# A change to a kernel

A Trainium2 kernel in Tile. Each change is traced through the code before it is run; then its result is given, and at the end why.

## The inputs

From the reference program:

~~~python
D_MODEL = 1024
BATCH = 1
SEQ = 1024
DEPTH = 1
DEC_BATCH = 8
DEC_SEQ = 4
PAST_LEN = 8192
PAGE_SIZE = 128
A_WIDTH = D_MODEL // 2
A_GROUPS = 4
A_GROUP_DIM = A_WIDTH // A_GROUPS
CHUNK = 128
B_HEADS = 8
HEAD_DIM = 64
B_WIDTH = B_HEADS * HEAD_DIM
KV_HEADS = 2
GQA = B_HEADS // KV_HEADS
BLOCK = 64
N_SELECT = 16
WINDOW = 512
CMP_HIDDEN = HEAD_DIM
N_KV_SLOTS = 6
N_PAGED_SLOTS = 4
QBLOCK = 128
D_FF = ((8 * D_MODEL // 3) + 127) // 128 * 128
CONV_W = 3
EPS = 1e-6
NEG = -1e30
FORCE_SCORE = 1e4
PAD_POS = -(2 ** 30)
KV_COLS = N_KV_SLOTS * KV_HEADS * HEAD_DIM
IN_COLS = 2 * A_WIDTH + B_WIDTH + KV_COLS + 3 * B_HEADS + 2 * D_MODEL
SPLIT_IDX = (2 * A_WIDTH, 2 * A_WIDTH + B_WIDTH, 2 * A_WIDTH + B_WIDTH + KV_COLS,
             2 * A_WIDTH + B_WIDTH + KV_COLS + 3 * B_HEADS)
kernel_name = "hybrid_gmlp_nsa_convffn_adaln_step"
~~~

The reference program's inputs, by name, type and shape:

~~~text
x_prompt: float32 [1, 1024, 1024]
x_sample: float32 [8, 4, 1024]
cache_kv: float32 [1, 640, 128, 4, 2, 64]
state_kv_win: float32 [1, 8, 512, 2, 2, 64]
state_ffn_conv: float32 [1, 8, 2, 5632]
page_table: int32 [8, 64]
c_prompt: float32 [1, 1024]
c_sample: float32 [8, 1024]
w_ada: float32 [1, 1024, 6144]
b_ada: float32 [1, 6144]
g_norm1: float32 [1, 1024]
w_in: float32 [1, 1024, 4376]
ln_v_g: float32 [1, 512]
ln_v_b: float32 [1, 512]
w_spatial: float32 [1, 4, 128, 128]
b_spatial: float32 [1, 4, 128]
cmp_pe: float32 [1, 2, 64, 64]
cmp_w1: float32 [1, 2, 64, 64, 64]
cmp_b1: float32 [1, 2, 64]
cmp_w2: float32 [1, 2, 64, 64]
cmp_b2: float32 [1, 2, 64]
w_branch_a: float32 [1, 512, 1024]
w_branch_b: float32 [1, 512, 1024]
w_out: float32 [1, 1024, 1024]
g_norm2: float32 [1, 1024]
w_up: float32 [1, 1024, 5632]
w_conv: float32 [1, 3, 5632]
b_conv: float32 [1, 5632]
w_down: float32 [1, 2816, 1024]
g_final: float32 [1024]
~~~

## The kernel

This version passes the check below. Parts that the changes do not touch are left out, as marked.

~~~python
from contextlib import ExitStack
import concourse.bass as bass
import concourse.tile as tile
from concourse import mybir
F32 = mybir.dt.float32
F32R = mybir.dt.float32r
BF = mybir.dt.bfloat16
I32 = mybir.dt.int32
AF = mybir.ActivationFunctionType
OP = mybir.AluOpType
AX = mybir.AxisListType
PSUM = bass.MemoryType.PSUM
R = 1056
NP = 1024
CH = ((0, 384), (384, 768), (768, 1056))
HR, HB = 528, 264
EPS = 1e-6
NEG = -1e30
AHEAD = 2
S2, S3 = 4, 2
EARLY = 8
TILES = (4, 5, 1, 6, 0, 7, 2, 3)
YP = (0, 1, 3, 5, 7), (2, 5)
VD = (0, 2, 4, 6, 8)
SCALE = {1: "dppd", 2: "ppddppdd"}
THIRD = (0, 1)
class TP:
    count = 0
    def __init__(self, pool):
        self.pool = pool
    def __call__(self, shape, dt=F32, tag=None, bufs=None):
        TP.count += 1
        kw = {"name": f"t{TP.count}"}
        if tag is not None:
            kw["tag"] = tag
            kw["bufs"] = bufs
        return self.pool.tile(shape, dt, **kw)
    def release(self):
        self.pool.release()
def step_kernel(tc, A):
    nc = tc.nc
    sync, act, dve, pool, pe = nc.sync, nc.scalar, nc.vector, nc.gpsimd, nc.tensor
    def mm(out, lhsT, rhs, start, stop):
        return pe.matmul(out, lhsT, rhs, start=start, stop=stop)
    def behind(ins):
        queue = ExitStack()
        for i in ins:
            queue.enter_context(tc.issue_after(i.ins))
        return queue
    def new_pool(name, side=None):
        kw = {} if side is None else {"side": side}
        return TP(tc.alloc_tile_pool(name=name, bufs=1, reuse_waits="tile", **kw))
    dram = TP(tc.alloc_tile_pool(name="dram", bufs=1, space=bass.MemoryType.DRAM))
    def psum_pool(n):
        return TP(tc.alloc_tile_pool(name=f"psum{n}", bufs=1, reuse_waits="tile", space=PSUM))
    psum = psum_pool(0)
    def pA():
        return psum([128, 512], F32, "A", 4)
    def pT():
        return psum([128, 512], F32, "T", 2)
    def pU():
        return psum([128, 512], F32, "U", 2)
    def pD():
        return psum([128, 2, 512], F32, "D", 2)
    def pM():
        return psum([128, 512], F32, "M", 4)
    C = new_pool("consts")
    C2 = new_pool("consts2", "right")
    S = new_pool("slots")
    NS = 24
    def slot(dt=F32):
        return S([128, R], dt, "S", NS)
# ... lines 73 to 106 left out
    def part(shift, mask):
        a = tmpi([128, 1], I32)
        dve.tensor_scalar(a, pi, shift, mask, op0=OP.logical_shift_right, op1=OP.bitwise_and)
        f = tmpi([128, 1])
        dve.tensor_copy(f, a)
        return f
    def col(shift, mask, n=128):
        a = tmpi([128, n], I32)
        dve.tensor_scalar(a, ci[:, 0:n], shift, mask, op0=OP.logical_shift_right, op1=OP.bitwise_and)
        f = tmpi([128, n])
        dve.tensor_copy(f, a)
        return f
# ... lines 119 to 158 left out
    W = new_pool("weights", "right")
    wq, RAWS = sync, 4
    R1 = new_pool("r1", "right")
    R0 = new_pool("r0")
    hblk = R1([32, 2, 64])
    pool.memset(hblk, 1.0)
    pool.affine_select(out=hblk, in_=hblk, pattern=[[-16, 2], [0, 64]], compare_op=OP.is_ge,
                       fill=0.0, base=0, channel_multiplier=1)
    pool.affine_select(out=hblk, in_=hblk, pattern=[[16, 2], [0, 64]], compare_op=OP.is_ge,
                       fill=0.0, base=15, channel_multiplier=-1)
    cT = R0([128, 8, 9])
    sync.dma_start(cT, A["cT"])
    X = R0([128, 8, R])
    xs = [X[:, k] for k in range(8)]
    def x_load(c):
        a, b = CH[c]
        for k in (0, 4):
            sync.dma_start(X[:, k:k + 4, a:b], A["xT"][k:k + 4, :, a:b].rearrange("k p r -> p k r"))
    x_load(0)
    bada = C2([128, 48])
    act.dma_start(bada, A["b_ada"])
# ... lines 180 to 182 left out
    dve.memset(sc, 0.0)
    th = R0([128, 8, 9])
    act.activation(th, cT, AF.Tanh, scale=0.5)
    dve.tensor_scalar(th, th, 0.5, 0.5, op0=OP.mult, op1=OP.add)
    dve.tensor_tensor(sc[:, :, 0:9], th, cT, op=OP.mult)
    mod = C([128, 48, 9])
    WP = 524
    def ada_load(ch, raw, per, queue):
        tiles = []
        for p0 in range(0, 8, per):
            t = raw()
            queue.dma_start(t, A["w_ada"][ch][:, p0 * 512:(p0 + per) * 512])
            tiles.append(t)
        return tiles
    def ada_chunk(ch, tiles, per, own, bank, bank2):
        ps = bank()
        for h in range(2):
            for g in range(4):
                k = 4 * h + g
                mm(ps[32 * g:32 * g + 32], sc[:, k], tiles[k // per][:, (k % per) * 512:(k % per + 1) * 512],
                   h == 0, h == 1)
        modev = own()
        yield act.copy(modev, ps)
        pt = bank2()
        v = pt[:, 0:64].rearrange("p (f c) -> p f c", c=16)
        for f in range(4):
            mm(v[:, f, 0:9], modev[:, f * 128:(f + 1) * 128], rep[:, 0:9], True, True)
        dve.tensor_tensor(mod[:, ch * 4:ch * 4 + 4], v[:, :, 0:9],
                          bada[:, ch * 4:ch * 4 + 4, None].to_broadcast([128, 4, 9]), op=OP.add)
    def mod_scale(which, norm, f=0, n=8):
        m = C([128, n, 9])
        dve.tensor_scalar(m, mod[:, which * 8 + f:which * 8 + f + n], 1.0, None, op0=OP.add)
        dve.tensor_tensor(m, m, g123[:, norm, f:f + n, None].to_broadcast([128, n, 9]), op=OP.mult)
        return m
    def row_sums(pv, ts):
        w = ts[0].shape[1]
        for i in range(-(-w // 128)):
            n = min(128, w - 128 * i)
            for k, t in enumerate(ts):
                m = mm(pv[0:n, i:i + 1], t[:, 128 * i:128 * i + n], ones, k == 0, k == len(ts) - 1)
        return m
    def rstd_rows(acc, a, b, pv=None):
        w = b - a
        m1 = None
        if pv is None:
            pv = pT()
            m1 = row_sums(pv, [acc])
        nt = -(-w // 128)
        v = C([128, 4], F32, "rs", 3)
        dve.memset(v, 1.0)
        full = w // 128
        dve.tensor_scalar(v[:, 0:full], pv[:, 0:full], 1.0 / 1024, EPS, op0=OP.mult, op1=OP.add)
        if full < nt:
            n = w - 128 * full
            dve.tensor_scalar(v[0:n, full:nt], pv[0:n, full:nt], 1.0 / 1024, EPS, op0=OP.mult, op1=OP.add)
        y = newton_rsqrt(v, 4)
        pr = pU()
        for i in range(nt):
            n = min(128, w - 128 * i)
            m2 = pe.transpose(pr[:, 128 * i:128 * i + n], y[0:n, i:i + 1].to_broadcast([n, 128]), ident[0:n, 0:n])
        return pr[:, 0:w], m1, m2
    def newton_rsqrt(v, n):
        y = C([128, n], F32, f"rs_y{n}", 3)
        t = C([128, n], F32, f"rs_t{n}", 3)
        act.activation(t, v, AF.Sqrt)
        dve.reciprocal(y, t)
        dve.tensor_tensor(t, y, y, op=OP.mult)
        dve.tensor_tensor(t, t, v, op=OP.mult)
        dve.tensor_scalar(t, t, -0.5, 1.5, op0=OP.mult, op1=OP.add)
        dve.tensor_tensor(y, y, t, op=OP.mult)
        return y
    def modulate(t, f, scale, shift, a, b, eng=dve):
        e = min(b, NP) - a
        act.activation(t[:, 0:e], t[:, 0:e], AF.Identity, scale=scale[:, f, 0:1], bias=shift[:, f, 0:1])
        if b > NP:
            ts = t[:, e:b - a].rearrange("p (b t) -> p b t", t=4)
            eng.tensor_tensor(ts, ts, scale[:, f, 1:9, None].to_broadcast([128, 8, 4]), op=OP.mult)
            eng.tensor_tensor(ts, ts, shift[:, f, 1:9, None].to_broadcast([128, 8, 4]), op=OP.add)
    def split(t, hi, lo):
        act.copy(hi, t)
        dve.tensor_tensor(lo, t, hi.bitcast(F32), op=OP.subtract)
    RB = R0([128, R])
    def x_stats(c):
        a, b = CH[c]
        sq = [R0([128, 384], F32, "sq", 8)[:, 0:b - a] for k in range(8)]
        for k in range(8):
            act.activation(sq[k], xs[k][:, a:b], AF.Square)
            if k:
                dve.tensor_tensor(sq[0], sq[0], sq[k], op=OP.add)
        pv = pT()
        row_sums(pv, sq[0:1])
        act.copy(RB[:, a:b], rstd_rows(None, a, b, pv)[0])
    def x_mult(c):
        a, b = CH[c]
        for k in range(8):
            (pool if k % 3 == 2 else dve).tensor_tensor(xs[k][:, a:b], xs[k][:, a:b], RB[:, a:b], op=OP.mult)
    def wload(src, n):
        raw = W([128, WP], F32, "raw", RAWS)[:, 0:n]
        wq.dma_start(raw, src)
        hi = W([128, WP], F32R, "hi", 4)[:, 0:n]
        lo = W([128, WP], F32R, "lo", 4)[:, 0:n]
        split(raw, hi, lo)
        return hi, lo
    def rows_weights(ch):
        return [wload(A["w_rows"][ch][:, p0 * 262:(p0 + 2) * 262], 524) for p0 in range(0, 8, 2)]
    half = lambda: slot()[:, 0:1024]
    early = {ch: ada_load(ch, half, 2, sync) for ch in (0, 2, 1, 3)}
    wr = rows_weights(2)
    x_load(1)
    x_load(2)
    x_stats(0)
    x_mult(0)
    for ch in (0, 2, 1, 3):
        for _ in ada_chunk(ch, early[ch], 2, lambda: slot()[:, 0:512], pU, pT):
            pass
    ptab = C2([8, 64], I32)
    act.dma_start(ptab, A["pt"])
    dve.tensor_scalar(ptab, ptab, 0, 639, op0=OP.max, op1=OP.min)
    w1s = [slot() for _ in range(4)]
    for i in range(4):
        sync.dma_start(w1s[i][:, 0:1024], A["w1"][:, i * 8:(i + 1) * 8].rearrange("p d c -> p (d c)"))
    pec = R1([128, 32, 2])
    act.dma_start(pec, A["pe"])
    w2 = C2([128, 2, 64])
    dve.memset(w2, 0.0)
    for s in range(2):
        act.dma_start(w2[64 * s:64 * s + 64, s], A["w2"][64 * s:64 * s + 64])
    b1 = C2([128, 1])
    act.dma_start(b1, A["b1"])
    b2k = C2([128, 1])
    for h in range(2):
        act.dma_start(b2k[64 * h:64 * h + 64], A["b2"][0:64])
    b2v = C2([128, 2, 64])
    act.dma_start(b2v, bass.AP(tensor=A["b2"].tensor, offset=A["b2"].offset + 64, ap=[[0, 128], [0, 2], [1, 64]]))
    wq = act
    A1 = [mod_scale(1, 0, f, 4) for f in (0, 4)]
    B1 = mod[:, 0:8]
    hh = [slot(F32R) for _ in range(8)]
    hl = [slot(F32R) for _ in range(8)]
    def h_tile(k, a, b):
        t = xs[k][:, a:b]
        e = min(b, NP) - a
        if k % 3 == 1:
            act.activation(t[:, 0:e], t[:, 0:e], AF.Identity, scale=A1[k // 4][:, k % 4, 0:1], bias=B1[:, k, 0:1])
        else:
            dve.tensor_scalar(t[:, 0:e], t[:, 0:e], A1[k // 4][:, k % 4, 0:1], B1[:, k, 0:1], op0=OP.mult, op1=OP.add)
        if b > NP:
            ts = t[:, e:b - a].rearrange("p (b t) -> p b t", t=4)
            dve.tensor_tensor(ts, ts, A1[k // 4][:, k % 4, 1:9, None].to_broadcast([128, 8, 4]), op=OP.mult)
            dve.tensor_tensor(ts, ts, B1[:, k, 1:9, None].to_broadcast([128, 8, 4]), op=OP.add)
        hi = act.copy(hh[k][:, a:b], t)
        return hi, (pool if k % 3 == 2 else dve).tensor_tensor(hl[k][:, a:b], t, hh[k][:, a:b].bitcast(F32),
                                                                 op=OP.subtract)
    def weights_t(src, K):
        hi, lo = [], []
        for p0 in range(0, K, 4):
            n = min(4, K - p0)
            a, b = wload(src[:, p0 * 128:(p0 + n) * 128], n * 128)
            for i in range(n):
                hi.append(a[:, i * 128:(i + 1) * 128])
                lo.append(b[:, i * 128:(i + 1) * 128])
        return hi, lo
    def products(w, xh, xl, a, b, evac, behind=(), bank=pA):
        ps = bank()[:, 0:b - a]
        K = len(xh)
        for k in reversed(range(K)):
            with ExitStack() as queue:
                for step, ins in behind:
                    if K - 1 - k >= step:
                        queue.enter_context(tc.issue_after(ins.ins))
                mm(ps, w[0][k], xh[k][:, a:b], k == K - 1, False)
                mm(ps, w[0][k], xl[k][:, a:b], False, False)
                mm(ps, w[1][k], xh[k][:, a:b], False, k == 0)
        evac(a, b, ps)
    def dense(src, K, xh, xl, evac, load_weights=weights_t):
        w = load_weights(src, K)
        for a, b in CH:
            products(w, xh, xl, a, b, evac)
    def after(t):
        dve.tensor_copy(t[0:1, 0:1], G[0:1, 6, 12:13])
        return t
    G = C2([128, 9, 24])
    vs_new = C2([128, 256])
    dve.memset(vs_new, 0.0)
    def rows(ch, steps=[(tt, k) for tt in range(9) for k in range(8)]):
        hi, lo = [], []
        for a, b in wr:
            for i in range(2):
                hi.append(a[:, i * 262:(i + 1) * 262])
                lo.append(b[:, i * 262:(i + 1) * 262])
        banks = {}
        for tt, k in steps:
            n = 128 if tt < 8 else 32
            c0 = tt * 128
            x0 = min(c0, R - 128)
            if k == 0:
                banks[tt] = pA()[:, 0:262]
            ps = banks[tt]
            mm(ps, hh[k][:, x0:x0 + 128], hi[k], k == 0, False)
            mm(ps, hh[k][:, x0:x0 + 128], lo[k], False, False)
            mm(ps, hl[k][:, x0:x0 + 128], hi[k], False, k == 7)
            if k < 7:
                continue
            ps = ps[c0 - x0:128]
            dve.tensor_copy(G[0:n, tt, 6 * ch:6 * ch + 6], ps[:, 256:262])
            if ch < 2:
                if ch == 0 and tt in VD:
                    dve.tensor_copy(vn[tt][:, ch * 256:(ch + 1) * 256], ps[:, 0:256])
                else:
                    act.copy(vn[tt][:, ch * 256:(ch + 1) * 256], ps[:, 0:256])
                if ch == 1:
                    act.activation(vn[tt], vn[tt], AF.Gelu_apprx_tanh)
                continue
            rk = R1([128, 256], F32, "rk", 3)[0:n]
            act.copy(rk, ps[:, 0:256])
            pool.dma_start(A["o_rows"][ch - 2][c0:c0 + n], rk)
            if ch == 3:
                if tt == 8:
                    dve.tensor_copy(vs_new[0:32], rk)
                continue
            if tt < 8:
                v = rk.rearrange("p (s h e d) -> p s h e d", s=2, h=2, e=2)
                for be in range(2):
                    for dh in range(2):
                        (dve if dh else pool).tensor_copy(
                            xb[64 * dh:64 * dh + 64, :, :, 2 * tt + be, :].rearrange("p d s h -> p s h d"),
                            v[64 * be:64 * be + 64, :, :, dh, :])
    LATE = 9
    KC, VC = slot(), slot()
    kc_of = lambda b: KC[:, b * 128:(b + 1) * 128]
    vc_of = lambda b: VC[:, b * 128:(b + 1) * 128]
    def w1(d, s):
        return w1s[d // 8][:, (d % 8) * 128 + 64 * s:(d % 8) * 128 + 64 * s + 64]
    b1t = C2([128, 1])
    pages, starts, freed = ([], []), [], {}
    def load_pages(items, after=None, share=(1, 4, 6), depth=2):
        for n in range(0, len(items), 4):
            i = items[n][2]
            own = len(starts) % 8 in share
            queue, kind = (act, mybir.EngineType.Activation) if own else (sync, mybir.EngineType.SP)
            before = pages[own]
            def load():
                return nc.values_load_multi_w_load_instructions(
                    ptab[i // 64:i // 64 + 1, i % 64:i % 64 + 4], engines=[kind],
                    min_val=0, max_val=639, skip_runtime_bounds_check_because="the table was clamped on chip")[1]
            with ExitStack() as order:
                if len(before) >= depth:
                    order.enter_context(tc.issue_after(before[-depth].ins))
                if own and after is not None:
                    order.enter_context(tc.issue_after(after.ins))
                rs = load()
            for (dst, src, _), r in zip(items[n:n + 4], rs):
                d = queue.dma_start(dst, src[bass.ds(r, 1)].rearrange("g p c -> p (g c)"))
            before.append(d)
# ... lines 437 to 439 left out
    def compress_load(n):
        b, half = n // 2, n % 2
        home = "b" if n >= LATE and n % 2 else "a"
        st = (R2B if home == "b" else PG)([128, 32, 256], F32, "st", 1)
        load_pages([(st[:, i], A["pcmp"], b * 64 + half * 32 + i) for i in range(32)], freed.get(home),
                   () if n == 5 else (1, 4, 6))
        paged[n] = st, home
    def compress(n):
        if n not in paged:
            compress_load(n)
        st, home = paged.pop(n)
        ps = pU()
        for d in range(32):
            for s in range(2):
                m = mm(ps[64 * s:64 * s + 64, 0:128], w1(d, s),
                       st[:, :, s * 128 + 4 * d:s * 128 + 4 * d + 4], d == 0, d == 31)
            if d == 0 and hidden:
                compress_end(m)
        return n, ps, home
    def compress_act(n, ps, home):
        g = PG([128, 2, 64], F32, "g", 1)
        freed[home] = act.activation(g.rearrange("p h n -> p n h"), ps[:, 0:128].rearrange("p (n h) -> p n h", h=2),
                                     AF.Gelu_apprx_tanh, bias=b1t)
        hidden.append((n, g))
    def compress_end(m=None):
        n, g = hidden.pop()
        b, half = n // 2, n % 2
        q0 = 64 * half
        pt = (pT if n >= 14 else pU)()
        with behind([m] if m else []):
            for h in range(2):
                mm(pt[64 * h:64 * h + 64, 0:64], w2[:, 0], g[:, h], True, True)
            for h in range(2):
                mm(pt[q0:q0 + 64, 64 + 64 * h:128 + 64 * h], g[:, h], w2[:, 1], True, True)
        with tc.high_priority() if n >= 14 else ExitStack():
            dve.tensor_scalar(kc_of(b)[:, 64 * half:64 * half + 64], pt[:, 0:64], b2k, None, op0=OP.add)
            dve.tensor_tensor(vc_of(b)[q0:q0 + 64], pt[q0:q0 + 64, 64:192],
                              b2v[q0:q0 + 64].rearrange("p h d -> p (h d)"), op=OP.add)
    last = []
    xc = R1([128, 32, 2, 33])
    xb = xc[:, :, :, 0:32].rearrange("p d s (n h) -> p d s n h", h=2)
    pool.tensor_copy(xc[:, :, :, 32], pec)
    for c in range(3):
        with behind(last):
            for k in range(8):
                last = h_tile(k, *CH[c])
        if c < 2:
            x_stats(c + 1)
            x_mult(c + 1)
        rows(2, [(tt, k) for h in (range(4), range(4, 8)) for tt in range(3 * c, 3 * c + 3) for k in h])
    R0.release()
    PG = new_pool("pages")
    with behind(last):
        wr = rows_weights(3)
    rows(3)
    wr = rows_weights(0)
    first = compress(0)
    kcb = C2([128, 2, 16])
    dve.memset(kcb, 0.0)
    vcb = C2([128, 4, 128])
    dve.memset(vcb, 0.0)
    ps = pU()
    for d in range(32):
        for s in range(2):
            mm(ps[64 * s:64 * s + 64, 0:33], w1(d, s), xc[:, d, s], d == 0, d == 31)
    dve.tensor_tensor(b1t, ps[:, 32:33], b1, op=OP.add)
    gp = R1([128, 32])
    act.activation(gp.rearrange("p (h n) -> p n h", h=2), ps[:, 0:32].rearrange("p (n h) -> p n h", h=2),
                   AF.Gelu_apprx_tanh, bias=b1t)
    pt = pT()
    for h in range(2):
        mm(pt[64 * h:64 * h + 64, 0:16], w2[0:64, 0], gp[0:64, 16 * h:16 * h + 16], True, True)
    for h in range(2):
        dve.tensor_scalar(kcb[64 * h:64 * h + 64, h], pt[64 * h:64 * h + 64, 0:16],
                          b2k[64 * h:64 * h + 64], None, op0=OP.add)
    pt = pT()
    mm(pt[0:32, 0:64], gp[64:128], w2[64:128, 1], True, True)
    vt = R1([32, 64])
    dve.tensor_tensor(vt, pt[0:32, 0:64], b2v[0:32, 0], op=OP.add)
    for j in range(4):
        dve.tensor_tensor(vcb[32 * j:32 * j + 32, j].rearrange("p (h d) -> p h d", h=2),
                          vt[:, None, :].to_broadcast([32, 2, 64]), hblk, op=OP.mult)
    compress_act(*first)
    R1.release()
    RV = new_pool("rv", "right")
    RV2 = new_pool("rv2", "right")
    vn = [RV([128, 512]) for _ in range(8)] + [RV([32, 512])]
    lng = after(RV2([128, 512], F32, "sg", 2))
    lnb = after(RV2([128, 512], F32, "sg", 2))
    sync.dma_start(lng, bass.AP(tensor=A["ln"].tensor, offset=A["ln"].offset, ap=[[0, 128], [1, 512]]))
    sync.dma_start(lnb, bass.AP(tensor=A["ln"].tensor, offset=A["ln"].offset + 512, ap=[[0, 128], [1, 512]]))
    wspf = after(RV2([128, 512]))
    wsp = wspf.rearrange("p (g t) -> p g t", g=4)
    sync.dma_start(wsp, A["wspT"])
    pool.affine_select(out=wsp, in_=wsp, pattern=[[0, 4], [1, 128]], compare_op=OP.is_ge,
                       fill=0.0, base=0, channel_multiplier=-1)
    bspf = after(RV2([128, 512]))
    bsp = bspf.rearrange("p (g t) -> p g t", g=4)
    sync.dma_start(bsp, bass.AP(tensor=A["b_sp"].tensor, offset=A["b_sp"].offset,
                                ap=[[0, 128], [128, 4], [1, 128]]))
    wsp4 = RV2([32, 4, 4])
    for b in range(8):
        sync.dma_start(wsp4[4 * b:4 * b + 4], A["wspT"][0:4, :, 0:4])
    wsps = RV2([32, 4, 8, 4])
    for g in range(4):
        dve.tensor_tensor(wsps[:, g], wsp4[:, g, None, :].to_broadcast([32, 8, 4]),
                          tri32[0:32].rearrange("p (b t) -> p b t", t=4), op=OP.mult)
    rows(0)
    wr = rows_weights(1)
    compress_act(*compress(1))
    rows(1)
    compress_act(*compress(2))
    mv = RV2([128, 9, 2])
    dve.memset(mv, 1.0)
    for tt in range(9):
        n = 128 if tt < 8 else 32
        st = RV2([128, 6], F32, "bn", 2)[0:n]
        dve.bn_stats(st, vn[tt])
        dve.bn_aggr(mv[0:n, tt], st)
    vv = C2([128, 9])
    dve.tensor_scalar(vv, mv[:, :, 1], EPS, None, op0=OP.add)
    y = newton_rsqrt(vv, 9)
    for tt in range(9):
        n = 128 if tt < 8 else 32
        dve.tensor_scalar(vn[tt], vn[tt], mv[0:n, tt, 0:1], y[0:n, tt:tt + 1],
                          op0=OP.subtract, op1=OP.mult)
        dve.tensor_tensor(vn[tt], vn[tt], lng[0:n], op=OP.mult)
        dve.tensor_tensor(vn[tt], vn[tt], lnb[0:n], op=OP.add)
    sync.dma_start(A["o_vch"], vn[8])
    act.activation(G[:, 0:8], G[:, 0:8], AF.Tanh, scale=0.5)
    act.activation(G[0:32, 8], G[0:32, 8], AF.Tanh, scale=0.5)
    dve.tensor_scalar(G[:, 0:8], G[:, 0:8], 0.5, 0.5, op0=OP.mult, op1=OP.add)
    dve.tensor_scalar(G[0:32, 8], G[0:32, 8], 0.5, 0.5, op0=OP.mult, op1=OP.add)
    sig_d = dram([16, 128, R])
    stored = []
    def merge_gate(j, sg):
        dense(A["w_t"][10 + j], 8, hh, hl,
              lambda a, b, ps, sg=sg: act.activation(sg[:, a:b], ps, AF.Tanh, scale=0.5))
        dve.tensor_scalar(sg, sg, 0.5, 0.5, op0=OP.mult, op1=OP.add)
        stored.append(pool.dma_start(sig_d[j], sg))
        return sg
    ya_d = dram([4, 128, R])
    for j in range(4):
        u = slot()
        dense(A["w_t"][j], 8, hh, hl,
              lambda a, b, ps, u=u: act.activation(u[:, a:b], ps, AF.Gelu_apprx_tanh))
        for s in range(3):
# ... lines 587 to 589 left out
            if s < 2:
                for i in range(4):
                    mm(ps[:, 128 * i:128 * i + 128], vn[4 * s + i][:, 128 * j:128 * j + 128], wsp[:, j], True, True)
                dve.tensor_tensor(tmp.rearrange("p (i t) -> p i t", t=128),
                                  ps.rearrange("p (i t) -> p i t", t=128),
                                  bsp[:, j, None, :].to_broadcast([128, 4, 128]), op=OP.add)
            else:
                mm(ps[:, 0:32], vn[8][:, 128 * j:128 * j + 128], wsps[:, j].rearrange("p b t -> p (b t)"), True, True)
                dve.tensor_tensor(tmp[:, 0:32].rearrange("p (b t) -> p b t", t=4),
                                  ps[:, 0:32].rearrange("p (b t) -> p b t", t=4),
                                  bsp[:, j, None, 0:4].to_broadcast([128, 8, 4]), op=OP.add)
            uc = u[:, 512 * s:512 * s + w]
            pool.tensor_tensor(uc, uc, tmp[:, 0:w], op=OP.mult)
        sync.dma_start(ya_d[j], u)
        if j % 2:
            compress_act(*compress(3 + j // 2))
# ... lines 606 to 608 left out
    QB = C2([128, 8, 2, 4, 4])
    dve.memset(QB, 0.0)
    k_new = C2([128, 2, 32])
    def query(j):
        q = slot()
        dense(A["w_t"][4 + j], 8, hh, hl,
              lambda a, b, ps, t=q: act.mul(t[:, a:b], ps, 0.125))
        for h in range(2):
            dve.tensor_copy(QB[64 * h:64 * h + 64, :, h, :, j],
                            q[64 * h:64 * h + 64, NP:R].rearrange("p (b t) -> p b t", t=4))
        pool.dma_start(q_d[j], q)
    kr_of = []
    def key(j):
        kr = slot()
        kr_of.append(kr)
        dense(A["w_t"][8 + j], 8, hh, hl, lambda a, b, ps, t=kr: act.copy(t[:, a:b], ps))
        dve.tensor_copy(k_new[:, j], kr[:, NP:R])
        pool.dma_start(A["o_k"][j], kr)
        if j == 1:
            for b in range(8):
                pool.dma_start(A["o_wsk"][b][:, 508:512], kr[:, NP + 4 * b:NP + 4 * b + 4])
    GR = C2([128, 2, 3])
    GS = C2([128, 8])
    MB = C2([128, 8, 32])
    YCW = C2([128, 2, 128])
    def small(w, tag, bufs):
        return C2([128, w], F32, tag, bufs)
    def blocks(gr, bank):
# ... lines 637 to 639 left out
        dve.tensor_tensor(gt, pt[:, 0:24].rearrange("p (b h) -> p b h", h=8),
                          head01[:, None, :].to_broadcast([128, 3, 8]), op=OP.mult)
        dve.tensor_reduce(GR[:, gr], gt, axis=AX.X, op=OP.add)
        g4 = small(4, "pg", 1)
# ... lines 644 to 651 left out
        su = small(1, "ps", 3)
        act.activation(p, ps[:, 0:128], AF.Exp, bias=nm, accum_out=su)
        r = small(1, "ps", 3)
        dve.tensor_scalar(r, su, 1e-30, None, op0=OP.max)
# ... lines 656 to 663 left out
        MA = small(128, "pa", 3)
# ... lines 665 to 677 left out
        pct = small(128, "pa", 3)
        act.copy(pct, pt[:, 0:128])
        yield 6
        pt = bank()
# ... lines 682 to 715 left out
    KX = new_pool("kx", "right")
    R3 = new_pool("r3", "right")
    KH, KL = [], []
    def key_tiles(j):
        k0, k1 = slot(F32R), slot(F32R)
        l0, l1 = slot(F32R), KX([128, NP], F32R) if j else slot(F32R)
        f = kr_of[j][:, 0:NP]
        for h, k, l in ((0, k0, l0), (1, k1, l1)):
            own, other = slice(64 * h, 64 * h + 64), slice(64 - 64 * h, 128 - 64 * h)
            act.copy(k[own, 0:NP], f[own])
            act.copy(k[other, 0:NP], f[own])
            dve.tensor_tensor(l[own, 0:NP], f[own], k[own, 0:NP].bitcast(F32), op=OP.subtract)
            dve.tensor_copy(l[other, 0:NP], l[own, 0:NP].bitcast(F32))
        KH.append((k0, k1))
        KL.append((l0, l1))
    def queries(i, l):
        c0 = 128 * i
        qs = slot(F32R)
        dve.tensor_copy(qs[0:1, 0:1], l[0:1, 0:1].bitcast(F32))
        for j in range(4):
            q = qt[j][:, c0:c0 + 128]
            for h in range(2):
                own, other = slice(64 * h, 64 * h + 64), slice(64 - 64 * h, 128 - 64 * h)
                c = (4 * h + j) * 128
                act.copy(qs[own, c:c + 128], q[own])
                dve.tensor_tensor(qs[other, c:c + 128], q[own], qs[own, c:c + 128].bitcast(F32), op=OP.subtract)
        return qs
    key_tiles(0)
    key_tiles(1)
    qt = [slot() for _ in range(4)]
    for j in range(4):
        sync.dma_start(qt[j], q_d[j])
    VV = [slot(), slot()]
    for i in range(2):
        sync.dma_start(VV[i][:, 0:1024].rearrange("p (k c) -> p k c", c=256),
                       A["o_rows"][1][512 * i:512 * i + 512].rearrange("(k p) c -> p k c", p=128))
    compress_act(*compress(14))
# ... lines 753 to 761 left out
    def page_buffer():
        n = len(uses)
        uses.append(None)
        assert n < 4 or uses[n - 4] is not None
        return n, R3S([128, 4, 4, 256], F32, f"st{n % 4}", 1), uses[n - 4] if n >= 4 else None
    YS = R3([128, 8, 32])
    near = {}
    def near_scores(gr):
        use, st, _ = page_buffer()
        st = st.rearrange("p a b c -> p (a b c)")
        wk = st[:, 0:2048].rearrange("p (b n) -> p b n", b=4)
        wv = st[:, 2048:4096].rearrange("p (b k c) -> p b k c", b=4, c=128)
        sync.dma_start(wk, A["wk"][4 * gr:4 * gr + 4].rearrange("b p n -> p b n"))
        for i in range(4):
            sync.dma_start(wv[:, i], A["wv"][4 * gr + i].rearrange("(k p) c -> p k c", p=128))
        ps = pM()
        for i in range(4):
# ... lines 779 to 789 left out
        su = R3([128, 1], F32, "sm1", 8)
        act.activation(s, s, AF.Exp, bias=nm, accum_out=su)
        dve.reciprocal(su, su)
        dve.tensor_scalar(s, s, su, GR[:, gr, 2:3], op0=OP.mult, op1=OP.mult)
        near[gr] = use, wv, s
    def near_turn(gr):
        use, wv, s = near[gr]
        pst = R3([128, 640], F32, "pst", 2)
        pt = pM()
        for k in range(4):
            pe.transpose(pt[:, 128 * k:128 * k + 128], s[:, 128 * k:128 * k + 128], ident)
        act.copy(pst[:, 0:512], pt)
        pt = pM()
        pe.transpose(pt[0:32, 0:128], s[:, 512:544], ident)
        pool.memset(pst[:, 512:640], 0.0)
        dve.tensor_copy(pst[0:32, 512:640], pt[0:32, 0:128])
        near[gr] = use, wv, pst
# ... lines 807 to 827 left out
        use, st, after = page_buffer()
# ... lines 829 to 846 left out
    def sel_turn(n, s):
        pst = R3([128, 640], F32, "pst", 2)
        pt = pM()
        for k in range(4):
            pe.transpose(pt[:, 128 * k:128 * k + 128], s[:, 128 * k:128 * k + 128], ident)
        dve.tensor_copy(pst[:, 0:512], pt)
        if n % 4 == 0:
            pt = pM()
            pe.transpose(pt[0:32, 0:128], s[:, 512:544], ident)
            pool.memset(pst[:, 512:544], 0.0)
            dve.tensor_copy(pst[0:32, 512:544], pt[0:32, 0:32])
        return pst
    def sel_values(n, use, st, pst):
        b, u = n // 4, n % 4
        po = pM()
        for k in range(4):
            for c in range(4):
                mm(po[32 * c:32 * c + 32, 0:128], pst[:, 128 * k + 32 * c:128 * k + 32 * c + 32],
                   st[:, c, k, 128:256], k == 0, k == 3 and not (u == 0 and c == 0))
        if u == 0:
            mm(po[0:32, 0:128], pst[:, 512:544], vs_new[:, 0:128], False, True)
        o = R3([128, 128], F32, "ou", 7)
        uses[use] = act.copy(o, po[:, 0:128])
        sel_state[b][2].append(o)
# ... lines 871 to 902 left out
    def ada_late():
        ch = next(ada_next)
        use, st, _ = page_buffer()
        st = st.rearrange("p a b c -> p (a b c)")
        for p0 in (0, 2048):
            sync.dma_start(st[:, p0:p0 + 2048], A["w_ada"][ch][:, p0:p0 + 2048])
        part = ada_chunk(ch, [st], 8, lambda: R3([128, 544], F32, "su", 2)[:, 0:512], pM, pM)
        uses[use] = next(part)
        return part
    def v_of(kt, branch, h):
        c0 = (kt % 4) * 256 + branch * 128 + 64 * h
        return VV[kt // 4][:, c0:c0 + 64]
# ... lines 915 to 945 left out
    def span_of(i, branch):
        first = max(0, i - 4) if branch else 0
        return first, i + 1 - first
    def scores(n, branch, heads):
# ... lines 950 to 954 left out
        L = 128 * nk
# ... lines 956 to 969 left out
        P = slot()
# ... lines 971 to 982 left out
    def attend(n):
        if n >= len(units):
            return []
        i, _ = units[n]
        state[n] = R3([128, 2, 2], F32, "m4", 4), R3([128, 2, 2], F32, "s4a", 4), {}
        return [lambda b=b, hs=hs: scores(n, b, hs) for b in range(2) for hs in (((0,), (1,)) if i >= 4 else ((0, 1),))]
# ... lines 989 to 991 left out
        i, _ = units[n]
        probs = state[n][2]
        def group(parts):
            pt = pM()
            c = 0
            for branch, h, k, w in parts:
                for b in range(k, k + w):
                    pe.transpose(pt[:, c:c + 128], probs[branch, h][:, 128 * b:128 * b + 128], ident)
                    c += 128
            c = 0
            for branch, h, k, w in parts:
                (act.copy if w > 2 else dve.tensor_copy)(probs[branch, h][:, 128 * k:128 * (k + w)], pt[:, c:c + 128 * w])
                c += 128 * w
# ... lines 1005 to 1020 left out
    def norm(n):
        i, j = units[n]
        s4 = state[n][1]
        dve.reciprocal(s4, s4)
        dve.tensor_tensor(s4, s4, G[:, i, 8:24].rearrange("p (b h g) -> p b h g", b=2, h=2)[:, :, :, j], op=OP.mult)
        f = R3([128, 256], F32, "f4", 1)
        pool.tensor_copy(f.rearrange("p (b h d) -> p b h d", b=2, h=2), s4[:, :, :, None].to_broadcast([128, 2, 2, 64]))
        state[n] += f,
    def values(n):
        i, j = units[n]
        _, _, probs, f = state.pop(n)
# ... lines 1032 to 1047 left out
    pending = []
    def later(steps, wait):
        pending.append([wait, steps])
    def one_more():
        for p in list(pending):
            p[0] -= 1
            if p[0] <= 0:
                wait = next(p[1], None)
                if wait is None:
                    pending.remove(p)
                else:
                    p[0] = wait
    held, turned = {}, {}
# ... lines 1061 to 1070 left out
            def turning():
                turned[m] = sel_turn(m, held[m][2])
                yield from ()
# ... lines 1074 to 1078 left out
    def ya_load():
        for i in (0, 2):
            use, st, _ = page_buffer()
            st = st.rearrange("p a b c -> p (a b c)")[:, 0:2 * R].rearrange("p (j r) -> p j r", r=R)
            sync.dma_start(st, ya_d[i:i + 2].rearrange("j p r -> p j r"))
            ya.extend([st[:, 0], st[:, 1]])
            uses[use] = ()
        use, st, _ = page_buffer()
        st = st.rearrange("p a b c -> p (a b c)").rearrange("p (m c) -> p m c", c=512)
        sync.dma_start(st, A["w_ba"].rearrange("m p c -> p m c"))
        return st
    def ya_split(j):
        a, l = slot(F32R), slot(F32R)
        split(ya[j], a, l)
        ah.append(a)
        al.append(l)
    def near_turning(gr):
        near_turn(gr)
        yield from ()
# ... lines 1098 to 1120 left out
        at = {rounds * q // len(mine): k for q, k in enumerate(mine)}
# ... lines 1122 to 1182 left out
    W = new_pool("weights3", "right")
    def raw_load(src, late=lambda t: t):
        t = late(W([128, 512], F32, "raw", 6))[:, 0:src.shape[1]]
        sync.dma_start(t, src)
        return t
    def weights(src, K, late=lambda t: t):
        w = [], []
        for k in range(0, K, 4):
            hi, lo = parts(raw_load(src[:, 128 * k:128 * min(k + 4, K)], late))
            w[0].extend(hi)
            w[1].extend(lo)
        return w
    def parts(x):
        n = x.shape[1]
        hi, lo = (W([128, 512], F32R, tag, 4)[:, 0:n] for tag in ("hi", "lo"))
        split(x, hi, lo)
        return [[t[:, c:c + 128] for c in range(0, n, 128)] for t in (hi, lo)]
# ... lines 1200 to 1213 left out
        def evac(a, b, ps, t=t, m=m):
            ins = dve.tensor_tensor(t[:, a:b], t[:, a:b], ps, op=OP.mult)
            pool.tensor_tensor(t[:, a:b], ma[m][:, a:b], t[:, a:b], op=OP.add)
            late.append(lambda: split(t[:, a:b], mh[m][:, a:b], ml[m][:, a:b]))
            if len(late) > 1:
                with tc.issue_after(ins.ins):
                    late.pop(0)()
# ... lines 1221 to 1223 left out
    def residual(x, f, gate, a, b, ps, base):
        e = min(b, NP)
        dve.scalar_tensor_tensor(x[:, a:e], ps[:, 0:e - a], gate[:, f, 0:1], base[:, a:e], op0=OP.mult, op1=OP.add)
        if b > NP:
            t = C([128, 8, 4], F32, "rt", 2)
            dve.tensor_tensor(t, ps[:, NP - a:R - a].rearrange("p (b t) -> p b t", t=4),
                              gate[:, f, 1:9, None].to_broadcast([128, 8, 4]), op=OP.mult)
            dve.tensor_tensor(x[:, NP:R].rearrange("p (b t) -> p b t", t=4),
                              base[:, NP:R].rearrange("p (b t) -> p b t", t=4), t, op=OP.add)
    def squares(acc, x, a, b, eng=dve):
        if acc is None:
            acc = N2([128, 384], F32, "acc", 2)[:, 0:b - a]
            act.activation(acc, x, AF.Square)
            return acc
        sq = N2([128, 384], F32, "sq", 2)[:, 0:b - a]
        act.activation(sq, x, AF.Square)
        eng.tensor_tensor(acc, acc, sq, op=OP.add)
        return acc
# ... lines 1242 to 1249 left out
    BS = [slot(F32R) for _ in range(8)]
    def h2_tile(k, rb, a, b, eng=dve):
        t = hr[k][:, a:b]
        dve.tensor_tensor(t, x1[k][:, a:b], rb, op=OP.mult)
        modulate(t, k, A2, B2, a, b, eng)
        e = min(b, HR)
        if e > a:
            split(hr[k][:, a:e], BS[k][:, a:e], BS[k][:, HR + a:HR + e])
# ... lines 1258 to 1276 left out
    RU = 1074
# ... lines 1278 to 1281 left out
    copied = []
    def half_products(w, x, banks, behind=()):
        steps = list(behind)
        for c in range(2):
# ... lines 1286 to 1295 left out
    def up_tile():
        up = R5B([128, RU], F32, "up", 3)
        pool.memset(up[:, 0:2], 0.0)
        return up
    def sample_of(t):
        return t[:, 1026:RU].rearrange("p (b t) -> p b t", t=6)[:, :, 2:6]
    def pieces(up, half):
        if half == 0:
            return [(up[:, 2 + HB * c:2 + HB * c + HB], c, 0, HB) for c in range(2)]
        return [(up[:, 2 + HR:2 + HR + HB], 0, 0, HB), (up[:, 2 + HR + HB:2 + NP], 1, 0, NP - HR - HB),
                (sample_of(up), 1, NP - HR - HB, 32)]
    def by4(t, n):
        return t.rearrange("p (b t) -> p b t", t=4) if n == 32 else t
    def conv(n, up):
        us = up[:, 1026:RU].rearrange("p (b t) -> p b t", t=6)
        copied.append(pool.tensor_copy(cout[:, n, 0:2], up[:, 1024:1026]))
        pool.tensor_copy(cout[:, n, 2:18].rearrange("p (b t) -> p b t", t=2), us[:, :, 4:6])
        acc = R5B([128, RU], F32, "acc", 2)
        w = RU - 2
        act.activation(acc[:, 0:w], up[:, 0:w], AF.Identity, scale=cw[:, n, 0:1], bias=cw[:, n, 3:4])
        dve.scalar_tensor_tensor(acc[:, 0:w], up[:, 1:1 + w], cw[:, n, 1:2], acc[:, 0:w], op0=OP.mult, op1=OP.add)
        dve.scalar_tensor_tensor(acc[:, 0:w], up[:, 2:2 + w], cw[:, n, 2:3], acc[:, 0:w], op0=OP.mult, op1=OP.add)
        return acc
    def first_products(j, behind=()):
        t = slot()
        for i, bank in enumerate((pA, pU)):
            X = [bank(), bank()]
            half_products([w[4 * i:4 * i + 4] for w in early[j]], BS[4 * i:4 * i + 4], X, behind[i:i + 1] if i == 0 else behind[1:])
            for c in range(2):
                act.copy(t[:, HR * i + HB * c:HR * i + HB * c + HB], X[c][:, 0:HB])
        return t
# ... lines 1327 to 1333 left out
        def add_up():
            eng = pool if j else dve
            eng.tensor_tensor(s1, a21, a22, op=OP.add)
            eng.tensor_tensor(s2, s1, a11, op=OP.subtract)
            eng.tensor_tensor(s3, a11, a21, op=OP.subtract)
            eng.tensor_tensor(s4, a12, s2, op=OP.subtract)
# ... lines 1340 to 1342 left out
    def pair(j, cst, raws, sums, add_up, begun=None):
        (a11, a12, a22), (s1, s2, s3, s4) = raws, sums
        ua = up_tile()
        if begun is None:
            w11 = parts(a11)
            X = [pA(), pA()]
# ... lines 1349 to 1360 left out
        def product(w, x, bank):
            X = [bank(), bank()]
            half_products(w, x, X)
            return X
        def add(up, half, banks, other=None):
            for o, c, c0, n in pieces(up, half):
                dve.tensor_tensor(o, by4(banks[c][:, c0:c0 + n], n), other(c, c0, n) if other else o, op=OP.add)
        def of_p1(c, c0, n):
            return by4(p1[:, HB * c + c0:HB * c + c0 + n], n)
        def of_ua(c, c0, n):
            return sample_of(ua) if n == 32 else ua[:, 2 + HR + HB * c + c0:2 + HR + HB * c + c0 + n]
# ... lines 1372 to 1377 left out
        Y = product(parts(a22), T4, pA)
# ... lines 1379 to 1382 left out
        if j:
            Y = product(parts(s1), T1, pT)
# ... lines 1385 to 1399 left out
    def windows(n):
        with tc.issue_after(copied[-1].ins):
            pool.dma_start(A["o_wsk"][n][:, 0:508], A["wk"][n][:, 4:512])
            pool.dma_start(A["o_wsv"][n][0:508], A["wv"][n][4:512])
# ... lines 1404 to 1406 left out
    def turned(x, t):
        act.copy(t[:, 0:HR], x)
        dve.tensor_tensor(t[:, HR:R], x, t[:, 0:HR].bitcast(F32), op=OP.subtract)
        return t
    def sums_of(k):
        h2_tile(k, *done)
        h2_tile(4 + k, *done)
        f = slot()
        F.append((f[:, 0:HR], f[:, HR:R]))
        dve.tensor_tensor(F[k][0], b2(4 + k), b2(k), op=OP.subtract)
        dve.tensor_tensor(F[k][1], F[k][0], b1(k), op=OP.add)
        turned(F[k][1], T2[k])
# ... lines 1419 to 1447 left out
    def late(t):
        if not ff[0]:
            dve.tensor_copy(t[0:1, 0:1], end.bitcast(F32)[0:1, 0:1])
        return t
    done = None
    ff = [[], [], []]
    def ff_pair(c):
        (a, b), k0 = CH[c], len(ff[c])
        w = b - a
        for k in (k0, k0 + 1):
            home = (0 if k < 6 else 1, 2 if k < 6 else 0 if k < 16 else 1, 0 if k < 6 else 1 if k < 16 else 2)[c]
            t = R6([128, 768], F32R, "ff", 16) if home == 1 else R6B([128, 768], F32R, "ff", 6) if home else slot(F32R)
            hi, lo = t[:, 0:w], t[:, 384:384 + w]
            sync.dma_start(lo.bitcast(F32), ff_d[k][:, a:b])
            split(lo.bitcast(F32), hi, lo)
            ff[c].append((hi, lo))
    def down_weights(m, k0, n):
        wd[m].extend(zip(*weights(A["w_down"][m][:, 128 * k0:128 * (k0 + n)], n, late)))
    def down(m, f, ps, k0, k1, behind=()):
        for k in range(k0, k1):
            with ExitStack() as queue:
                for step, ins in behind:
                    if k >= step:
                        queue.enter_context(tc.issue_after(ins.ins))
                mm(ps, wd[m][k][0], f[k][0], k == 0, False)
                mm(ps, wd[m][k][0], f[k][1], False, False)
                mm(ps, wd[m][k][1], f[k][0], False, k == 21)
    def y_tile(m, rb, a, b):
        if m in YP[a == CH[2][0]]:
            pool.tensor_tensor(x1[m][:, a:b], x1[m][:, a:b], rb, op=OP.mult)
        else:
            dve.scalar_tensor_tensor(x1[m][:, a:b], x1[m][:, a:b], g123[:, 2, m:m + 1], rb, op0=OP.mult, op1=OP.mult)
        (act if m % 2 and a == CH[2][0] else sync).dma_start(A["o_y"][m][:, a:b], x1[m][:, a:b])
# ... lines 1481 to 1554 left out
def layouts(np, i):
# ... lines 1556 to 1566 left out
    def stat(a):
        K, M = a.shape
        return a.reshape(K // 128, 128, M // 128, 128).transpose(2, 1, 0, 3).reshape(M // 128, 128, K)
    f["w_t"] = stat(wt)
    rows = []
# ... lines 1572 to 1600 left out
_OUTS = {
# ... lines 1602 to 1604 left out
def kernel(**inputs):
# ... lines 1606 to 1611 left out
    for k, a in arrays.items():
        args[k] = nc.dram_tensor(k, a.shape, mybir.dt.from_np(a.dtype), kind="ExternalInput").ap()
    for k, s in _OUTS.items():
        args[k] = nc.dram_tensor(k, s, F32, kind="ExternalOutput").ap()
# ... lines 1616 to 1619 left out
    rows, kt = r["o_rows"], r["o_k"]
# ... lines 1621 to 1631 left out
~~~

## The check

Each version is built for the chip and then run in the instruction-level simulator with its race detector on. The run must end, and the outputs must be finite and agree with the reference within bounds. A version can fail by a data race, a semaphore race, a deadlock, NaN or inf, wrong values, a read of memory that it has not written, or a refusal by the build. The simulator fills memory that was never written with NaN and refuses most reads of bytes that still belong to an earlier tile. Tile gives a tile its slot at its first write; tiles of one tag take their slots in the order in which the code first writes them, while other ready work may be reordered; a deadlock over slots is found when the kernel is built. The race detector takes semaphore waits and drains, with what follows from them, as order. Queue order serves between TensorE's matmuls and transposes, except in the row-tile case below; on another engine it does not order a compute instruction's write after an earlier compute instruction's read, whatever the distance. It also counts as data races, when nothing orders them, two engines on one PSUM bank and 32-partition quadrant, reads included; two matmuls from different row tiles of one tiling mode into one bank and quadrant; and two Pool instructions in which different Q7 cores both read or both write the same 16 partitions, the cores being counted from each operand's start partition. A wait on an engine's compute instruction covers its earlier compute instructions. Most reads of SBUF or PSUM bytes last written under another tensor's name are refused, padding included.

## Change 1, to the kernel above

~~~diff
--- before.py
+++ after.py
@@ -264,13 +264,15 @@
     RB = R0([128, R])
     def x_stats(c):
         a, b = CH[c]
-        sq = [R0([128, 384], F32, "sq", 8)[:, 0:b - a] for k in range(8)]
+        sq = []
         for k in range(8):
+            sq.append(R0([128, 384], F32, "sq", 4)[:, 0:b - a])
             act.activation(sq[k], xs[k][:, a:b], AF.Square)
-            if k:
-                dve.tensor_tensor(sq[0], sq[0], sq[k], op=OP.add)
+            if k not in (0, 5):
+                t = sq[0 if k < 5 else 5]
+                (dve if k < 5 else pool).tensor_tensor(t, t, sq[k], op=OP.add)
         pv = pT()
-        row_sums(pv, sq[0:1])
+        row_sums(pv, [sq[0], sq[5]])
         act.copy(RB[:, a:b], rstd_rows(None, a, b, pv)[0])
     def x_mult(c):
         a, b = CH[c]
@@ -289,9 +291,13 @@
     early = {ch: ada_load(ch, half, 2, sync) for ch in (0, 2, 1, 3)}
     wr = rows_weights(2)
     x_load(1)
-    x_load(2)
     x_stats(0)
     x_mult(0)
+    pairs = [slot(F32R) for _ in range(4)]
+    raws = [R0([128, 1048]) for _ in range(2)]
+    for p in range(2):
+        sync.dma_start(raws[p], A["w_rows"][3][:, 1048 * p:1048 * p + 1048])
+    x_load(2)
     for ch in (0, 2, 1, 3):
         for _ in ada_chunk(ch, early[ch], 2, lambda: slot()[:, 0:512], pU, pT):
             pass
@@ -322,6 +328,20 @@
     def h_tile(k, a, b):
         t = xs[k][:, a:b]
         e = min(b, NP) - a
+        if a:
+            A0, B0 = A1[k // 4][:, k % 4, 0:1], B1[:, k, 0:1]
+            dve.scalar_tensor_tensor(t[:, 0:e], t[:, 0:e], A0, RB[:, a:a + e], op0=OP.mult, op1=OP.mult)
+            hi, lo = hh[k][:, a:b], hl[k][:, a:b]
+            act.activation(hi[:, 0:e], t[:, 0:e], AF.Identity, bias=B0)
+            if b > NP:
+                ts, rs = (x.rearrange("p (b t) -> p b t", t=4) for x in (t[:, e:b - a], RB[:, NP:R]))
+                pool.tensor_tensor(ts, ts, rs, op=OP.mult)
+                pool.tensor_tensor(ts, ts, A1[k // 4][:, k % 4, 1:9, None].to_broadcast([128, 8, 4]), op=OP.mult)
+                pool.tensor_tensor(ts, ts, B1[:, k, 1:9, None].to_broadcast([128, 8, 4]), op=OP.add)
+                pool.tensor_copy(hi[:, e:b - a], t[:, e:b - a])
+                pool.tensor_tensor(lo[:, e:b - a], t[:, e:b - a], hi[:, e:b - a].bitcast(F32), op=OP.subtract)
+            return dve.scalar_tensor_tensor(lo[:, 0:e], t[:, 0:e], B0, hi[:, 0:e].bitcast(F32),
+                                            op0=OP.add, op1=OP.subtract)
         if k % 3 == 1:
             act.activation(t[:, 0:e], t[:, 0:e], AF.Identity, scale=A1[k // 4][:, k % 4, 0:1], bias=B1[:, k, 0:1])
         else:
@@ -330,9 +350,9 @@
             ts = t[:, e:b - a].rearrange("p (b t) -> p b t", t=4)
             dve.tensor_tensor(ts, ts, A1[k // 4][:, k % 4, 1:9, None].to_broadcast([128, 8, 4]), op=OP.mult)
             dve.tensor_tensor(ts, ts, B1[:, k, 1:9, None].to_broadcast([128, 8, 4]), op=OP.add)
-        hi = act.copy(hh[k][:, a:b], t)
-        return hi, (pool if k % 3 == 2 else dve).tensor_tensor(hl[k][:, a:b], t, hh[k][:, a:b].bitcast(F32),
-                                                                 op=OP.subtract)
+        act.copy(hh[k][:, a:b], t)
+        return (pool if k % 3 == 2 else dve).tensor_tensor(hl[k][:, a:b], t, hh[k][:, a:b].bitcast(F32),
+                                                           op=OP.subtract)
     def weights_t(src, K):
         hi, lo = [], []
         for p0 in range(0, K, 4):
@@ -364,7 +384,7 @@
     G = C2([128, 9, 24])
     vs_new = C2([128, 256])
     dve.memset(vs_new, 0.0)
-    def rows(ch, steps=[(tt, k) for tt in range(9) for k in range(8)]):
+    def rows(ch, wr, steps=[(tt, k) for tt in range(9) for k in range(8)]):
         hi, lo = [], []
         for a, b in wr:
             for i in range(2):
@@ -475,24 +495,24 @@
             dve.tensor_scalar(kc_of(b)[:, 64 * half:64 * half + 64], pt[:, 0:64], b2k, None, op0=OP.add)
             dve.tensor_tensor(vc_of(b)[q0:q0 + 64], pt[q0:q0 + 64, 64:192],
                               b2v[q0:q0 + 64].rearrange("p h d -> p (h d)"), op=OP.add)
-    last = []
     xc = R1([128, 32, 2, 33])
     xb = xc[:, :, :, 0:32].rearrange("p d s (n h) -> p d s n h", h=2)
     pool.tensor_copy(xc[:, :, :, 32], pec)
     for c in range(3):
-        with behind(last):
-            for k in range(8):
-                last = h_tile(k, *CH[c])
-        if c < 2:
-            x_stats(c + 1)
-            x_mult(c + 1)
-        rows(2, [(tt, k) for h in (range(4), range(4, 8)) for tt in range(3 * c, 3 * c + 3) for k in h])
+        for k in range(8):
+            last = h_tile(k, *CH[c])
+        with behind([] if c else [last]):
+            if c == 0:
+                for p, t in enumerate(pairs):
+                    split(raws[p // 2][:, p % 2 * 524:p % 2 * 524 + 524], t[:, 0:524], t[:, 524:1048])
+            if c < 2:
+                x_stats(c + 1)
+        for ch, w in ((2, wr), (3, [(t[:, 0:524], t[:, 524:1048]) for t in pairs])):
+            rows(ch, w, [(tt, k) for h in (range(4), range(4, 8)) for tt in range(3 * c, 3 * c + 3) for k in h])
     R0.release()
     PG = new_pool("pages")
-    with behind(last):
-        wr = rows_weights(3)
-    rows(3)
-    wr = rows_weights(0)
+    with behind([last]):
+        wr = rows_weights(0)
     first = compress(0)
     kcb = C2([128, 2, 16])
     dve.memset(kcb, 0.0)
@@ -544,10 +564,10 @@
     for g in range(4):
         dve.tensor_tensor(wsps[:, g], wsp4[:, g, None, :].to_broadcast([32, 8, 4]),
                           tri32[0:32].rearrange("p (b t) -> p b t", t=4), op=OP.mult)
-    rows(0)
+    rows(0, wr)
     wr = rows_weights(1)
     compress_act(*compress(1))
-    rows(1)
+    rows(1, wr)
     compress_act(*compress(2))
     mv = RV2([128, 9, 2])
     dve.memset(mv, 1.0)
~~~

### Trace

1. The diff, hunk by hunk.
 - `x_stats`: tag "sq" drops from 8 to 4 buffers. Squares 0..4 sum into `sq[0]` on DVE and 5..7 into `sq[5]` on Pool. `row_sums` gets two tiles.
 - Start-up: `x_load(2)` moves later. `pairs` (4 tiles of tag "S") and `raws` (2 x 1048 fp32 in R0) are new, with two sync DMAs of `w_rows[3]`.
 - `h_tile`: for `a > 0` the RB multiply is folded in, and `hi`/`lo` are made from `t` plus a bias. The return value becomes one instruction.
 - `rows` takes `wr`.
 - The chunk loop drops `x_mult(c+1)`, splits the raws at c == 0 and runs rows 2 and 3 per chunk. `rows_weights(3)` and `rows(3)` disappear.
 - `rows(0, wr)` and `rows(1, wr)` are call changes.

2. Can four "sq" slots deadlock? The first writes are Squares k = 0..7 on Activation. k = 0..3 take four slots. k = 4 needs one back: `sq[1]` has its last reader in the k = 1 add. k = 5 takes the slot of `sq[2]`, k = 6 that of `sq[3]`, and k = 7 that of `sq[4]`. Only `sq[0]` and `sq[5]` stay live to `row_sums`, so two slots keep turning. This needs slots from a free set rather than a fixed ring. Tag "S" already works so, with `w1s` outliving many short `slot()` tiles. No cycle.

3. Is the sum still right? `t = sq[0 if k < 5 else 5]`: k = 1..4 add to 0, and k = 6, 7 add to 5. All eight are covered once. In `row_sums`, column i gets start at k == 0 and stop at k == 1, with i outermost. For 288 columns the widths are 128, 128, 32. The start of column i+1 clears bits in the bank but not data, as the Trainium skill's PSUM page says, and column i is already complete. The Pool adds have SBUF operands only, from partition 0, so each core stays on its own 16 partitions.

4. Do the four `pairs` overrun 24 "S" slots? `pairs` is created before the `modev` tiles, but a slot is given at first write. That is `act.copy` in `split`, after `h_tile(0..7)` of chunk 0. Order of first writes: early 4 x 4 = 16, modev 4, w1s 4, hh and hl 16, pairs 4. Early and modev tiles end with the `ada_chunk` calls, whose results h_tile needs anyway. Live afterwards: 4 + 8 + 8 + 4 = 24, exactly the 24 available.

5. Do KC and VC make that 26? Their only printed first write is in `compress_end`. `compress(0)` runs while `hidden` holds nothing appended by printed code; `compress_act(*first)` appends later, so the first call comes in `compress(1)`, after `rows(0, wr)`. The last read of `pairs` is in rows 3 of c = 2, before that. Live is then 22. Later code already holds 22 plus two `kr`, 24, so a hidden long-lived slot in the earlier left-out lines would not have fitted there either. Closed, with no slack.

6. Are the split weights the right bytes? `raws[p]` covers columns 1048p..1048p+1048; two make 8 x 262 = 2096. Pair 0 reads raws[0] 0..524, pair 1 reads 524..1048, pair 3 reads raws[1] 524..1048, which is w_rows columns 1572..2096. This matches p0 = 0, 2, 4, 6. Each slot holds hi at 0..524 and lo at 524..1048, within 1056 columns. The tail 1048..1055 is never read. In `rows`, i = 0, 1 takes 262 each, giving 8 entries. Both DMAs write raws under that name before the split reads them.

7. `h_tile` at c = 1, k = 0: a = 384, b = 768, e = 384. DVE writes t = t*A0*RB; RB[384:768] comes from `x_stats(1)` in iteration c = 0. That call's Squares read t unscaled, traced before the in-place write, so Tile orders the write after them. Activation writes hi = t + B0 as F32R. DVE writes lo = (t + B0) - hi. t keeps the unbiased value, so hi + lo is the biased one. Chunk 0 still goes through `x_mult(0)` and the old path, so no chunk is scaled twice or missed.

8. `h_tile` at c = 2: a = 768, e = 256. The first STT covers 0..256 with RB[768:1024]. Pool handles 256..288: times RB[1024:1056], times A1 samples, plus B1 samples, then copy to hi and subtract to lo. Views are [128, 8, 4] against broadcasts of the same shape. The halves are disjoint in columns. Pool has no PSUM operand. Does Pool round on an F32R write? The old `hl` subtract already wrote F32R from Pool; the copy is a new form, and the Trainium skill does not say how it rounds. It touches 32 columns; nothing printed makes it wrong.

9. `behind([last])` at c = 0: k = 7 has 7 % 3 = 1, so last is a DVE subtract. DVE instructions of the splits and `x_stats(1)` queue after it. It needs hh[7] from Activation, which depends on none of those later steps. For c > 0 the list is empty. After the loop, last is the DVE STT of c = 2, while `rows_weights(0)` needs hi/lo buffers freed by rows 2, all traced earlier. No cycle.

10. Rows per chunk: steps c = 1 are tt 3..5, k 0..3 then 4..7, so three "A" banks are open out of four. rows 3 opens three more as rows 2's are evacuated. For tt = 8, x0 = 928 and columns 928..1055 are written in c = 2. `rk` has 3 buffers, each read by its DMA, and some by copies too. G columns 18..23 and `vs_new` are filled before their readers. The `after` helper reads G[.., 6, 12], from rows 2, as before.

11. The moved `x_load(2)` is only behind DMAs into fresh R0 space, and precedes its first reader, `x_stats(2)` at c = 1. Removed edges: the old `behind(last)` edges around `h_tile` were ordering for speed; data dependencies remain tracked.

12. Space in R0: sq saves 4 x 1536 = 6144 bytes, raws add 2 x 4192 = 8384, net +2240. Printed parts: S 101376, R0 about 53120, W 25344, R1 about 12700, together about 192500 of about 208 KiB. The consts pools take perhaps 15 to 18 KB more, partly in left-out lines. The total cannot be closed but appears to fit narrowly.

13. Weighing: no fault was found. The riskiest new access is the first write of `pairs` with 24 slots live, closed by `compress_end` being the first writer of KC and VC, only after rows 3. Remaining doubts are the 2240 bytes in R0 and Pool's F32R copy. The forecast is a pass.

Verdict before the run: it passes the check (chance of passing: 77 in 100).

### Result

The version passed the check. It also gave the right result on a Trainium2 chip.

## Why change 1 passed

A near version deadlocked:

~~~text
DeadlockException: Deadlock detected!
Tile t107_378 (needed by I-537, InstTensorCopy from kernel.py::262) is waiting for a slot of tag 'S' of pool 'slots' (bufs=24); all of that tag's slots are held by t104_375, t105_376, t106_377, t109_380, t123_456, t124_457, t125_458, t126_459, t134_483, t135_484, t136_485, t137_486, t138_487, t139_488, t140_489, t141_490, t142_491, t143_492, t144_493, t145_494, t146_495, t147_496, t148_497, t149_498.
Tile t264_1844 (needed by I-1845, InstDMACopy from kernel.py::283) is waiting for a slot of tag 'raw' of pool 'weights' (bufs=4); all of that tag's slots are held by t218_1277, t221_1283, t224_1289, t227_1295.
[cut]
~~~

From that version to this one:

~~~diff
--- before.py
+++ after.py
@@ -267,5 +267,5 @@
         sq = []
         for k in range(8):
-            sq.append(R0([128, 384], F32, "sq", 5)[:, 0:b - a])
+            sq.append(R0([128, 384], F32, "sq", 4)[:, 0:b - a])
             act.activation(sq[k], xs[k][:, a:b], AF.Square)
             if k not in (0, 5):
@@ -295,7 +295,7 @@
     x_mult(0)
     pairs = [slot(F32R) for _ in range(4)]
-    raws = [slot() for _ in range(2)]
+    raws = [R0([128, 1048]) for _ in range(2)]
     for p in range(2):
-        sync.dma_start(raws[p][:, 0:1048], A["w_rows"][3][:, 1048 * p:1048 * p + 1048])
+        sync.dma_start(raws[p], A["w_rows"][3][:, 1048 * p:1048 * p + 1048])
     x_load(2)
     for ch in (0, 2, 1, 3):
~~~

The tightest place is tag "S" with `NS = 24`. When the last of `pairs` is first written by `act.copy` in `split`, the live tiles are 4 of `w1s`, 8 of `hh`, 8 of `hl` and the 4 `pairs`: 24. `raws = [R0([128, 1048]) for _ in range(2)]` keeps the staging tiles out of that count.

The near version took them with `slot()`. By creation order, t104 to t107 are likely `pairs` and t108, t109 likely `raws`. The message lists t104, t105, t106, t109 and 20 others as holders, with t107 waiting. The 20 others fit `w1s` (t123 to t126) and `hh`, `hl` (t134 to t149). t108 is gone because the splits of pairs 0 and 1 had read it. t109 could be freed only after pair 3 was split out of it, and that split needs t107: 25 slots wanted, 24 present. The wait for 'raw' is likely a consequence.

The deciding rule is Tile's: a slot is given at first write and freed after the last access, as the message shows. `early` and `modev` tiles are gone by then. KC and VC, by the printed lines, are first written in `compress_end` after rows 3. The four "sq" slots suffice because only `sq[0]` and `sq[5]` stay live up to `row_sums`.

The trace in hindsight. The forecast was right. Step 4 decided it, with 4 + 8 + 8 + 4 = 24, and step 1 had placed `raws` in R0; the trace never says that two staging tiles in "S" would have overfilled it. Step 12's printed sum recounts to 192512 bytes, but its constants figure is a guess; the passed build settles that the pools fit. Step 5 rests partly on left-out lines about other "S" tiles. Step 8's doubt about Pool's F32R copy is settled by the simulator pass and, separately, by the right result on the chip.

To carry over. When a change adds long-lived tiles to a full tag, count the live slots at the last new tile's first write, and include any source tile of the same tag that only that write can free.
